# A change to a kernel

A Trainium2 kernel in Tile for eight cores. Each change is traced through the code before it is run; then its result is given, and at the end why.

## The reference

~~~python
import jax, jax.numpy as jnp
from jax import lax
import numpy as np
D_MODEL = 1024
BATCH = 1
SEQ = 2048
DEPTH = 1
CHUNK = 64
HEAD_DIM = 64
N_HEADS_SB = 4
N_HEADS_CH = 8
CONV_CH = 256
CONV_WIDTH = 3
N_PREV_CHUNKS = 8
BAND = (N_PREV_CHUNKS + 1) * CHUNK
REL_CLIP = 128
Q_BLOCK = 128
D_SB = N_HEADS_SB * HEAD_DIM
D_CH = N_HEADS_CH * HEAD_DIM
D_MIX = D_SB + D_CH + CONV_CH
D_IN = 3 * D_SB + 3 * D_CH + 3 * CONV_CH
N_OUT_GROUPS = D_MIX // HEAD_DIM
D_FF = ((8 * D_MODEL // 3 + 255) // 256) * 256
EPS = 1e-6
kernel_name = "hybrid_stickbreak_chunkattn_shortconv_block"
def rmsnorm(x, w):
    xf = x.astype(jnp.float32)
    y = xf * lax.rsqrt(jnp.mean(xf * xf, axis=-1, keepdims=True) + EPS)
    return (y * w.astype(jnp.float32)).astype(x.dtype)
def group_rmsnorm(y, w):
    b, s, _ = y.shape
    yg = y.astype(jnp.float32).reshape(b, s, N_OUT_GROUPS, HEAD_DIM)
    yg = yg * lax.rsqrt(jnp.mean(yg * yg, axis=-1, keepdims=True) + EPS)
    return (yg.reshape(b, s, D_MIX) * w.astype(jnp.float32)).astype(y.dtype)
def to_heads(t):
    b, s, _ = t.shape
    return t.reshape(b, s, -1, HEAD_DIM).transpose(0, 2, 1, 3)
def from_heads(t):
    b, h, s, d = t.shape
    return t.transpose(0, 2, 1, 3).reshape(b, s, h * d)
def stick_breaking_attention(q, k, v):
    b, h, s, d = q.shape
    n = s // Q_BLOCK
    qb = (q.astype(jnp.float32) * (d ** -0.5)).reshape(b, h, n, Q_BLOCK, d)
    kb = k.astype(jnp.float32).reshape(b, h, n, Q_BLOCK, d)
    vb = v.astype(jnp.float32).reshape(b, h, n, Q_BLOCK, d)
    idx = jnp.arange(Q_BLOCK)
    after_mat = (idx[:, None] > idx[None, :]).astype(jnp.float32)
    diag_mask = idx[None, :] < idx[:, None]
    out = jnp.zeros((b, h, n, Q_BLOCK, d), jnp.float32)
    carry = jnp.zeros((b, h, n, Q_BLOCK), jnp.float32)
    for o in range(n):
        z = jnp.einsum('bhnqd,bhnkd->bhnqk', qb[:, :, o:], kb[:, :, :n - o])
        log_rest = jax.nn.log_sigmoid(-z)
        if o == 0:
            log_rest = jnp.where(diag_mask, log_rest, 0.0)
        after = jnp.einsum('bhnqj,js->bhnqs', log_rest, after_mat) + carry[:, :, o:, :, None]
        w = jnp.exp(jax.nn.log_sigmoid(z) + after)
        if o == 0:
            w = jnp.where(diag_mask, w, 0.0)
        out = out.at[:, :, o:].add(jnp.einsum('bhnqk,bhnkd->bhnqd', w, vb[:, :, :n - o]))
        carry = carry.at[:, :, o:].add(jnp.sum(log_rest, axis=-1))
    return out.reshape(b, h, s, d).astype(v.dtype)
def chunked_relpos_attention(q, k, v, rel_bias):
    b, h, s, d = q.shape
    nc = s // CHUNK
    pad = N_PREV_CHUNKS * CHUNK
    qc = (q.astype(jnp.float32) * (d ** -0.5)).reshape(b, h, nc, CHUNK, d)
    kpad = jnp.pad(k, ((0, 0), (0, 0), (pad, 0), (0, 0))).reshape(b, h, nc + N_PREV_CHUNKS, CHUNK, d)
    vpad = jnp.pad(v, ((0, 0), (0, 0), (pad, 0), (0, 0))).reshape(b, h, nc + N_PREV_CHUNKS, CHUNK, d)
    band_idx = jnp.arange(nc)[:, None] + jnp.arange(N_PREV_CHUNKS + 1)[None, :]
    kb = kpad[:, :, band_idx].reshape(b, h, nc, BAND, d).astype(jnp.float32)
    vb = vpad[:, :, band_idx].reshape(b, h, nc, BAND, d).astype(jnp.float32)
    scores = jnp.einsum('bhcqd,bhckd->bhcqk', qc, kb)
    p = jnp.arange(CHUNK)[:, None]
    m = jnp.arange(BAND)[None, :]
    rel = jnp.clip(N_PREV_CHUNKS * CHUNK + p - m, -REL_CLIP, REL_CLIP) + REL_CLIP
    bias = rel_bias.astype(jnp.float32)[:, rel]
    valid = jnp.repeat(band_idx >= N_PREV_CHUNKS, CHUNK, axis=1)
    scores = jnp.where(valid[None, None, :, None, :], scores + bias[None, :, None], -jnp.inf)
    probs = jax.nn.softmax(scores, axis=-1)
    out = jnp.einsum('bhcqk,bhckd->bhcqd', probs, vb)
    return out.reshape(b, h, s, d).astype(v.dtype)
def short_conv_mixer(gate_b, gate_c, xc, conv_w):
    hc = gate_c * xc
    y = lax.conv_general_dilated(
        hc, conv_w[:, None, :].astype(hc.dtype), window_strides=(1,),
        padding=[(CONV_WIDTH - 1, 0)], dimension_numbers=('NWC', 'WIO', 'NWC'),
        feature_group_count=CONV_CH)
    return gate_b * y
def swiglu(x, w_gate, w_up, w_down):
    return (jax.nn.silu(x @ w_gate) * (x @ w_up)) @ w_down
def setup_float32(seed: int = 0) -> dict:
    key = jax.random.key(0)
    ks = jax.random.split(key, 14)
    f32 = jnp.float32
    def gain(k, n):
        return 1.0 + 0.02 * jax.random.normal(k, (DEPTH, n), f32)
    return {
        "x": jax.random.normal(ks[0], (BATCH, SEQ, D_MODEL), f32),
        "attn_norm_w": gain(ks[1], D_MODEL),
        "w_in": jax.random.normal(ks[2], (DEPTH, D_MODEL, D_IN), f32) * D_MODEL ** -0.5,
        "q_norm_w": gain(ks[3], HEAD_DIM),
        "k_norm_w": gain(ks[4], HEAD_DIM),
        "rel_bias": 0.1 * jax.random.normal(ks[5], (DEPTH, N_HEADS_CH, 2 * REL_CLIP + 1), f32),
        "conv_w": jax.random.normal(ks[6], (DEPTH, CONV_WIDTH, CONV_CH), f32) * CONV_WIDTH ** -0.5,
        "out_norm_w": gain(ks[7], D_MIX),
        "w_out": jax.random.normal(ks[8], (DEPTH, D_MIX, D_MODEL), f32) * D_MIX ** -0.5,
        "ffn_norm_w": gain(ks[9], D_MODEL),
        "w_gate": jax.random.normal(ks[10], (DEPTH, D_MODEL, D_FF), f32) * D_MODEL ** -0.5,
        "w_up": jax.random.normal(ks[11], (DEPTH, D_MODEL, D_FF), f32) * D_MODEL ** -0.5,
        "w_down": jax.random.normal(ks[12], (DEPTH, D_FF, D_MODEL), f32) * D_FF ** -0.5,
    }
def reference_float32(x, attn_norm_w, w_in, q_norm_w, k_norm_w, rel_bias, conv_w, out_norm_w,
              w_out, ffn_norm_w, w_gate, w_up, w_down):
    widths = [D_SB] * 3 + [D_CH] * 3 + [CONV_CH] * 3
    split_points = [int(v) for v in np.cumsum(widths)[:-1]]
    for l in range(DEPTH):
        h = rmsnorm(x, attn_norm_w[l])
        proj = h @ w_in[l]
        (q_a, k_a, v_a, q_b, k_b, v_b, g_b, g_c, x_c) = jnp.split(proj, split_points, axis=-1)
        y_sb = from_heads(stick_breaking_attention(to_heads(q_a), to_heads(k_a), to_heads(v_a)))
        qh = rmsnorm(to_heads(q_b), q_norm_w[l])
        kh = rmsnorm(to_heads(k_b), k_norm_w[l])
        y_ch = from_heads(chunked_relpos_attention(qh, kh, to_heads(v_b), rel_bias[l]))
        y_cv = short_conv_mixer(g_b, g_c, x_c, conv_w[l])
        y = group_rmsnorm(jnp.concatenate([y_sb, y_ch, y_cv], axis=-1), out_norm_w[l])
        x = x + y @ w_out[l]
        x = x + swiglu(rmsnorm(x, ffn_norm_w[l]), w_gate[l], w_up[l], w_down[l])
    return x
_drawn_inputs = setup_float32
def setup_float32(seed=0):
    import zlib
    import numpy as np
    out = dict(_drawn_inputs(seed))
    spreads = {}
    factors = {'q_norm_w': 4.525,
     'k_norm_w': 5.723,
     'out_norm_w': 3.726,
     'ffn_norm_w': 5.106,
     'rel_bias': 3.528}
    for name, (base, spread) in spreads.items():
        noise = np.random.default_rng([zlib.crc32(name.encode()), seed]).standard_normal(out[name].shape)
        drawn = base * np.exp(spread * noise) if base else spread * noise
        out[name] = __import__('jax').numpy.asarray(drawn.astype(out[name].dtype))
    for name, factor in factors.items():
        out[name] = (out[name] * factor).astype(out[name].dtype)
    return out
def setup_inputs():
    return {k: jnp.asarray(v).astype(jnp.bfloat16) for k, v in setup_float32(0).items()}
def reference(**inputs):
    out = reference_float32(**{k: v.astype(jnp.float32) for k, v in inputs.items()})
    return jax.tree.map(lambda v: v.astype(jnp.bfloat16), out)
~~~

## The kernel

This version passes the check below.

~~~python
from contextlib import ExitStack
import numpy as np
import concourse.bass as bass
import concourse.tile as tile
from concourse import mybir
from concourse.kernels.custom_comms.operand import get_peer_info
from concourse.libnrt import TRN2_NUM_CORES_PER_NODE, ArmIdentity
ARMS = [ArmIdentity(k, n=TRN2_NUM_CORES_PER_NODE) for k in range(TRN2_NUM_CORES_PER_NODE)]
AT = {a.logical: a.pa for a in ARMS}
BF = mybir.dt.bfloat16
FP = mybir.dt.float32
HF = mybir.dt.float16
AF = mybir.ActivationFunctionType
OP = mybir.AluOpType
AX = mybir.AxisListType
EPS = 1e-6
GROUPS = [list(range(8))]
NEG = -30000.0
def input_shard_spec():
    chip = ("core_a", "core_b", "hbm")
    return {"rel_bias": (None, chip, None), "x": (None, chip, None)}
def kernel(tc, ins, outs):
    nc = tc.nc
    out = outs[0]
    pidg = nc.gpsimd.partition_id()
    def dep(after, before):
        tc.add_manual_dep(
            after.ins, before.ins.name,
            mybir.DependencyInfo(mybir.DependencyClass.NoSync, mybir.DependencyReason.DATA),
            reason="order",
        )
    state = {"load": None, "phase": []}
    def act_phase(name):
        ld = nc.scalar.preload_act_table_set(name)
        for i in state["phase"]:
            dep(ld, i)
        state["load"] = ld
        state["phase"] = [ld]
    def act(*a, **k):
        i = nc.scalar.activation(*a, **k)
        dep(i, state["load"])
        state["phase"].append(i)
        return i
    with (
        tc.sbuf_pool(name="const", bufs=1) as cp,
        tc.sbuf_pool(name="wts", bufs=1) as wp,
        tc.sbuf_pool(name="act", bufs=1) as ap,
        tc.sbuf_pool(name="work", bufs=2) as kp,
        tc.tile_pool(name="dram", bufs=1, space=bass.MemoryType.DRAM) as dp,
        tc.psum_pool(name="ps", bufs=1) as pp,
        tc.manual_schedule(engines={mybir.EngineType.PE, mybir.EngineType.Activation, mybir.EngineType.DVE}),
    ):
        g = nc.gpsimd
        v = nc.vector
        mm = nc.tensor.matmul
        KQ, V0, VW = 384, 384, 132
        HAL = KQ + 2 * VW
        MSG = HAL + 4
        def et(name, dt=FP):
            return pp.tile([128, 512 if dt == FP else 1024], dt, name=name, tag="e", bufs=6)
        def ot(name):
            return pp.tile([128, 512], FP, name=name, tag="o", bufs=2)
        def rows(a):
            return a.rearrange("(r p) -> r p", p=128)
        onw = ins["out_norm_w"]
        prm0 = cp.tile([8, 128], BF, name="prm0")
        prq = cp.tile([1, 128], BF, name="prq")
        prm = cp.tile([32, 128], BF, name="prm")
        prh = cp.tile([1, 128], BF, name="prh")
        rbrow = cp.tile([1, 384], BF, name="rbrow")
        rbt = cp.tile([1, 384], BF, name="rbt")
        ident = cp.tile([128, 128], BF, name="ident")
        identh = cp.tile([128, 128], HF, name="identh")
        zer = cp.tile([128, 512], BF, name="zer")
        v.memset(zer[:], 0.0)
        v.memset(prm[:], 0.0)
        v.memset(rbt[:], 0.0)
        nc.scalar.dma_start(out=prm0[:], in_=rows(ins["attn_norm_w"][0, :]))
        nc.scalar.dma_start(out=prq[:, 0:64], in_=ins["q_norm_w"][0:1, :])
        nc.scalar.dma_start(out=prq[:, 64:128], in_=ins["k_norm_w"][0:1, :])
        act_phase("natural_log_exp_and_others")
        x = ins["x"]
        xr = ap.tile([128, 2, 1024], BF, name="xr")
        for t in range(2):
            nc.sync.dma_start(out=xr[:, t, :], in_=x[0, t * 128:(t + 1) * 128, :])
        table = np.zeros((8, 128, 16), np.float32)
        for c in range(8):
            if c < 7:
                table[c, :, 8 + c + 1] = 1.0
            table[c, :, 1] = float(c % 2)
            table[c, :, 2] = 1.0 - float(c % 2)
            table[c, :, 3] = float((c // 2) % 2)
            table[c, :, 4] = 1.0 - float((c // 2) % 2)
            for i in range(2):
                table[c, 64 + 2 * c + i, 5 + i] = -1.0
                table[c, 96 + 2 * c + i, 5 + i] = -1.0
        tab = nc.inline_tensor(table, name="core_table")
        ct = cp.tile([128, 16], FP, name="ct")
        g.memset(ident[:], 0.0)
        g.affine_select(out=ident[:], in_=ident[:], pattern=[[-1, 128]], compare_op=OP.not_equal, fill=1.0, base=0, channel_multiplier=1)
        v.tensor_copy(out=identh[:], in_=ident[:])
        g.dma_start(out=ct[:], in_=tab[bass.ds(pidg, 1), :, :].rearrange("c p n -> (c p) n"))
        g.dma_start(out=rbrow[0:1, 0:257], in_=ins["rel_bias"][0, 0:1, :])
        g.dma_start(out=prm[8:16, :], in_=rows(ins["ffn_norm_w"][0, :]))
        g.dma_start(out=prm[16:24, :], in_=rows(onw[0, :]))
        g.dma_start(out=prm[24:30, :], in_=ins["conv_w"][0].rearrange("w (r p) -> (w r) p", p=128))
        g.dma_start(out=prh[0:1, 0:64], in_=onw[0:1, bass.ds(pidg * 64 + 256, 64)])
        g.dma_start(out=prh[0:1, 64:128], in_=onw[0:1, bass.ds((pidg // 2) * 64, 64)])
        w_in = ins["w_in"][0].rearrange("(k p) n -> p k n", p=128)
        wi = {}
        def w8(shape, name):
            return wp.tile(shape, BF, name=name, tag="w8", bufs=9)
        def ldw(*parts):
            t = w8([128, 8, 512], "wi")
            o = 0
            for a, n in parts:
                nc.sync.dma_start(out=t[:, :, o:o + n], in_=w_in[:, :, a:a + n])
                for q in range(0, n, 64):
                    wi[a + q] = (t, o + q)
                o += n
        def wcol(k, c0, n):
            t, o = wi[c0]
            return t[:, k, o:o + n]
        ldw((0, 512))
        ldw((768, 256), (1280, 256))
        ldw((1024, 256), (1536, 256))
        ldw((1792, 512))
        ldw((512, 256), (2304, 256))
        ldw((2560, 512))
        anti = cp.tile([128, 128], BF, name="anti")
        blk = cp.tile([128, 128], BF, name="blk")
        wm65 = cp.tile([65, 128], BF, name="wm65")
        negT = cp.tile([128, 128], HF, name="negT")
        dmask = kp.tile([128, 128], FP, name="dmask", tag="b2", bufs=4)
        farm = cp.tile([128, 64], BF, name="farm")
        fark = cp.tile([128, 64], BF, name="fark")
        cw = cp.tile([128, 144], HF, name="cw")
        H = cp.tile([128, 256], BF, name="H")
        def sel(t, base, pat, cm, cmp, fill):
            g.affine_select(out=t[:], in_=t[:], pattern=pat, compare_op=cmp, fill=fill, base=base, channel_multiplier=cm)
        g.memset(anti[:], 0.0)
        sel(anti, -127, [[1, 128]], 1, OP.not_equal, 1.0)
        g.memset(negT[:], -1.0)
        sel(negT, 0, [[-1, 128]], 1, OP.is_ge, 0.0)
        g.memset(dmask[:], 1.0)
        sel(dmask, 0, [[1, 128]], -1, OP.is_gt, 0.0)
        srcA = ap.tile([128, 8, MSG], HF, name="srcA", tag="t8a", bufs=1)
        recvA = ap.tile([128, 8, MSG], HF, name="recvA", tag="t11", bufs=1)
        qa = ap.tile([128, 2048], HF, name="qa")
        ka = ap.tile([128, 2048], HF, name="ka")
        mp = ap.tile([128, 16, 65], BF, name="mp")
        mx = cp.tile([128, 16], FP, name="mx")
        mxd = cp.tile([128, 16], FP, name="mxd")
        g.memset(mp[:], 0.0)
        g.memset(wm65[0:64, :], 1.0 / 64)
        g.memset(wm65[64:65, :], EPS)
        g.memset(farm[0:64, :], 0.0)
        g.memset(farm[64:128, :], NEG)
        g.memset(fark[0:64, :], NEG)
        g.memset(fark[64:128, :], 0.0)
        g.memset(cw[:], 0.0)
        g.memset(cw[:, 64:80], 1.0)
        g.memset(cw[:, 96:112], 1.0)
        v.memset(blk[:], 0.0)
        v.memset(blk[0:64, 0:64], 1.0 / 64)
        v.memset(blk[64:128, 64:128], 1.0 / 64)
        v.memset(mx[:], 3.0e38)
        v.memset(srcA[64:128, :, 256:384], 0.0)
        for t in range(2):
            v.memset(srcA[:, :, V0 + t * VW + 64:V0 + t * VW + 65], 1.0)
            v.memset(srcA[:, :, V0 + t * VW + 129:V0 + t * VW + 132], 0.0)
        g.memset(qa[64:128, :], 0.0)
        g.memset(ka[64:128, :], 0.0)
        g.memset(ka[64:65, :], 1.0)
        cols = cp.tile([128, 40], FP, name="cols")
        nw = cp.tile([128, 8], FP, name="nw")
        pw = et("pw")
        def warm(n, cnt=512):
            for _ in range(n):
                mm(pw[:, 0:cnt], lhsT=zer[:, 0:128], rhs=zer[:, 0:cnt], start=True, stop=True)
        warm(12)
        xT = ap.tile([128, 8, 256], HF, name="xT", tag="t4a", bufs=1)
        def rms_rows(src, n, d, tag):
            junk = kp.tile([128, 1024], BF, name="junk", tag="b2", bufs=4)
            st = kp.tile([128, 4], FP, name="st" + tag, bufs=4)
            h = d // 2
            v.tensor_tensor_reduce(out=junk[0:n, h:d], in0=src[:, h:d], in1=src[:, h:d], scale=1.0 / d, scalar=EPS,
                                   op0=OP.mult, op1=OP.add, accum_out=st[0:n, 3:4])
            act(junk[0:n, 0:h], src[:, 0:h], AF.Square, accum_out=st[0:n, 0:1])
            act(st[0:n, 1:2], st[0:n, 0:1], AF.Ln, bias=st[0:n, 3:4], scale=1.0 / d)
            act(st[0:n, 2:3], st[0:n, 1:2], AF.Exp, scale=-0.5)
            return st[0:n, 2:3]
        def bcol(c0, n, m):
            return cols[:, c0:c0 + n].unsqueeze(2).to_broadcast([128, n, m])
        xss = []
        pt = et("pt", BF)
        nc.tensor.transpose(pt[:, 0:8], prm0[:, :], ident[0:8, 0:8])
        for t in range(2):
            r = rms_rows(xr[:, t, :], 128, 1024, "x")
            xs = kp.tile([128, 1024], HF, name="xs", tag="b2", bufs=4)
            v.tensor_scalar(out=xs[:], in0=xr[:, t, :], scalar1=r, scalar2=None, op0=OP.mult)
            xss.append(xs)
            if t == 0:
                v.tensor_copy(out=nw[:], in_=pt[:, 0:8])
        for t in range(2):
            px = et("px", HF)
            for k in range(8):
                nc.tensor.transpose(px[:, k * 128:(k + 1) * 128], xss[t][:, k * 128:(k + 1) * 128], identh[:])
            warm(3)
            nk = 5
            v.tensor_tensor(out=xT[:, 0:nk, t * 128:(t + 1) * 128], in0=px[:, 0:nk * 128].rearrange("p (k n) -> p k n", k=nk),
                            in1=nw[:, 0:nk].unsqueeze(2).to_broadcast([128, nk, 128]), op=OP.mult)
            for k in range(nk, 8):
                act(xT[:, k, t * 128:(t + 1) * 128], px[:, k * 128:(k + 1) * 128], AF.Copy, scale=nw[:, k:k + 1])
        def mm2(po_, lo, c0, c1):
            for k in range(8):
                for half_, cc_ in ((0, c0), (1, c1)):
                    mm(po_[half_ * 64:half_ * 64 + 64, lo:lo + 256], lhsT=wcol(k, cc_, 64), rhs=xT[:, k, 0:256], start=(k == 0), stop=(k == 7))
        def mm1(po_, lo, c0):
            for k in range(8):
                mm(po_[:, lo:lo + 256], lhsT=wcol(k, c0, 128), rhs=xT[:, k, 0:256], start=(k == 0), stop=(k == 7))
        sA5 = srcA[0:64].rearrange("p (i e u) c -> p i e u c", i=2, e=2)
        pk = et("pk")
        for i in range(2):
            mm1(pk, i * 256, 256 + 128 * i)
        for e in range(2):
            act(sA5[:, :, e, 0, 0:256], pk[e * 64:e * 64 + 64].rearrange("p (i c) -> p i c", i=2), AF.Copy)
        v.tensor_copy(out=sA5[:, :, :, 1, 0:256].rearrange("p i e c -> p (i e) c"), in_=sA5[:, :, :, 0, 0:256].rearrange("p i e c -> p (i e) c"))
        v.tensor_copy(out=srcA[64:128, :, 0:256].rearrange("p s (i c) -> p s i c", i=2),
                      in_=ct[64:128, 5:7].unsqueeze(1).unsqueeze(3).to_broadcast([64, 8, 2, 128]))
        pq = et("pq")
        for i in range(2):
            mm1(pq, i * 256, 128 * i)
        for e in range(2):
            dst = sA5[:, :, e, :, 256:384]
            src = pq[e * 64:e * 64 + 64].rearrange("p (i u c) -> p i u c", i=2, u=2)
            if e == 0:
                v.tensor_scalar(out=dst, in0=src, scalar1=0.125, scalar2=None, op0=OP.mult)
            else:
                act(dst, src, AF.Copy, scale=0.125)
        def exchange(recv, src, acquire=None):
            with tc.collective(replica_groups=GROUPS, shared_outs=[recv], sems=1) as cc:
                inc = cc.remote_dma_broadcast_einops(recv, src, remote_sem=cc.sems[0], rearrange="R p S c -> S p R c")
                cc.wait_inc(cc.sems[0], inc, acquire=[recv])
        exchange(recvA[:, :, 0:KQ], srcA[:, :, 0:KQ])
        ptq = et("ptq", BF)
        nc.tensor.transpose(ptq[:, 0:1], prq[:, :], ident[0:1, 0:1])
        wqk = cp.tile([128, 1], FP, name="wqk")
        v.tensor_scalar(out=wqk[0:64, :], in0=ptq[0:64, 0:1], scalar1=0.125, scalar2=None, op0=OP.mult)
        v.tensor_copy(out=wqk[64:128, :], in_=ptq[64:128, 0:1])
        srcB = ap.tile([128, 8, 256], HF, name="srcB", tag="t4b", bufs=1)
        recvB = ap.tile([128, 8, 256], HF, name="recvB")
        pend = []
        def qk_norm():
            pb_, sq_, p_ = pend.pop(0)
            pm = et("pm")
            mm(pm[:], lhsT=blk[:], rhs=sq_[:], start=True, stop=True)
            rs = kp.tile([128, 512], FP, name="rs", tag="rs", bufs=2)
            act(rs[:], pm[:], AF.Ln, bias=EPS)
            act(rs[:], rs[:], AF.Exp, scale=-0.5)
            v.scalar_tensor_tensor(out=srcB[:, p_ * 2:p_ * 2 + 2, :].rearrange("p s c -> p (s c)"), in0=pb_[:],
                                   scalar=wqk[:, 0:1], in1=rs[:], op0=OP.mult, op1=OP.mult)
        for piece in range(4):
            pb = et("pb")
            for s in range(2):
                S = piece * 2 + s
                mm2(pb, s * 256, 768 + 64 * S, 1280 + 64 * S)
            sq = kp.tile([128, 512], BF, name="sq", tag="P", bufs=5)
            act(sq[:], pb[:], AF.Square)
            if pend:
                qk_norm()
            pend.append((pb, sq, piece))
            if piece == 1:
                rbc = cp.tile([1, 1], FP, name="rbc")
                v.tensor_copy(out=rbc[:], in_=rbrow[0:1, 256:257])
                v.tensor_scalar(out=rbt[0:1, 0:257], in0=rbrow[0:1, 0:257], scalar1=rbc[:, 0:1], scalar2=None, op0=OP.subtract)
                rbd = dp.tile([1, 384], BF, name="rbd")
                nc.sync.dma_start(out=rbd[:], in_=rbt[:])
                rbv = rbd[:]
                nc.sync.dma_start(out=H[:], in_=bass.AP(rbv.tensor, rbv.offset + 1, [[1, 128], [1, 256]]))
        vt = [srcA[:, :, V0 + t * VW:V0 + (t + 1) * VW] for t in range(2)]
        pvc = []
        for t in range(2):
            pc_ = et("pvc")
            for k in range(8):
                mm(pc_[:], lhsT=xT[:, k, t * 128:(t + 1) * 128], rhs=wcol(k, 1792, 512), start=(k == 0), stop=(k == 7))
            pvc.append(pc_)
            if t == 0:
                qk_norm()
                exchange(recvB[:], srcB[:])
                act_phase("softplus")
                Me = cp.tile([128, 128], HF, name="Me")
                Mo = cp.tile([128, 128], HF, name="Mo")
                Ne = cp.tile([128, 128], BF, name="Ne")
                No = cp.tile([128, 128], BF, name="No")
                v.tensor_scalar(out=Me[:], in0=dmask[:], scalar1=ct[:, 2:3], scalar2=ct[:, 1:2], op0=OP.mult, op1=OP.add)
                v.tensor_scalar(out=Mo[:], in0=dmask[:], scalar1=ct[:, 1:2], scalar2=None, op0=OP.mult)
                v.tensor_scalar(out=Ne[:], in0=Me[:], scalar1=1.0, scalar2=-NEG, op0=OP.subtract, op1=OP.mult)
                v.tensor_scalar(out=No[:], in0=Mo[:], scalar1=1.0, scalar2=-NEG, op0=OP.subtract, op1=OP.mult)
                MM, NM = (Me, Mo), (Ne, No)
            v.tensor_copy(out=vt[t][:, :, 0:64], in_=pc_[:].rearrange("p (s d) -> p s d", s=8))
        sbs = ExitStack()
        sbp = sbs.enter_context(tc.sbuf_pool(name="sb", bufs=1))
        pC = [ot("pC") for b in range(2)]
        for b in range(2):
            mm(pC[b][:], lhsT=zer[:, 0:128], rhs=zer[:], start=True, stop=False)
        def kA(kb):
            return recvA[:, kb // 2, (kb % 2) * 128:(kb % 2) * 128 + 128]
        def qA(lo_j, hi_j):
            return recvA[:, lo_j:hi_j, 256:384]
        sp = {}
        cpend = []
        def carry():
            kb, lo_j, hi_j = cpend.pop(0)
            b = lo_j // 4
            mm(pC[b][:, (lo_j - 4 * b) * 128:(hi_j - 4 * b) * 128], lhsT=cw[:, 16 - kb:144 - kb], rhs=sp[kb][:, (lo_j - kb // 2) * 128:(hi_j - kb // 2) * 128],
               start=False, stop=(kb == 0))
        def sb1(kb, lo_j, hi_j):
            j0 = kb // 2
            n = (hi_j - lo_j) * 128
            pz = et("pz")
            mm(pz[:, 0:n], lhsT=kA(kb), rhs=qA(lo_j, hi_j), start=True, stop=True)
            if kb not in sp:
                sp[kb] = sbp.tile([128, (8 - j0) * 128], HF, name=f"sp{kb}")
            o = (lo_j - j0) * 128
            act(sp[kb][:, o:o + n], pz[:, 0:n], AF.Softplus)
            if lo_j == j0:
                g.tensor_tensor(out=sp[kb][:, 0:128], in0=sp[kb][:, 0:128], in1=MM[kb % 2][:], op=OP.mult)
            cpend.append((kb, lo_j, hi_j))
            if len(cpend) > 4:
                carry()
        pieces = []
        for kb in range(15, -1, -1):
            j0 = kb // 2
            if j0 < 4:
                pieces += [(kb, 4, 8), (kb, j0, 4)]
            else:
                pieces += [(kb, j0, 8)]
        def sbn(n):
            for _ in range(n):
                if pieces:
                    sb1(*pieces.pop(0))
        sbn(2)
        for t in range(2):
            pvs = et("pvs")
            for k in range(8):
                mm(pvs[:, 0:256], lhsT=xT[:, k, t * 128:(t + 1) * 128], rhs=wcol(k, 512, 256), start=(k == 0), stop=(k == 7))
            v.tensor_copy(out=vt[t][:, :, 65:129].rearrange("p (h u) d -> p h u d", u=2),
                          in_=pvs[:, 0:256].rearrange("p (h d) -> p h d", h=4).unsqueeze(2).to_broadcast([128, 4, 2, 64]))
            sbn(2)
        pth = et("pth", BF)
        nc.tensor.transpose(pth[:, 0:1], prh[:, :], ident[0:1, 0:1])
        ptc = et("ptc", BF)
        nc.tensor.transpose(ptc[:, 0:32], prm[:, :], ident[0:32, 0:32])
        v.tensor_copy(out=cols[:, 0:31], in_=ptc[:, 0:31])
        v.tensor_copy(out=cols[:, 31:32], in_=pth[:, 0:1])
        v.tensor_tensor(out=cols[0:64, 32:33], in0=cols[0:64, 31:32], in1=ct[0:64, 2:3], op=OP.mult)
        v.tensor_tensor(out=cols[0:64, 33:34], in0=cols[0:64, 31:32], in1=ct[0:64, 1:2], op=OP.mult)
        v.tensor_tensor(out=cols[64:128, 34:35], in0=cols[64:128, 31:32], in1=ct[64:128, 4:5], op=OP.mult)
        v.tensor_tensor(out=cols[64:128, 35:36], in0=cols[64:128, 31:32], in1=ct[64:128, 3:4], op=OP.mult)
        yc = ap.tile([128, 2, 256], BF, name="yc")
        sqc = kp.tile([128, 512], BF, name="sqc", tag="sqc", bufs=1)
        ycf = kp.tile([128, 512], FP, name="ycf", tag="ycf", bufs=1)
        hcs = {}
        def conv1(c):
            pg, px_ = et("pg"), et("pxc")
            for p_, c0 in ((pg, 2560), (px_, 2816)):
                for k in range(8):
                    mm(p_[:, 0:256], lhsT=wcol(k, c0 + c * 128, 128), rhs=xT[:, k, :], start=(k == 0), stop=(k == 7))
            gc = kp.tile([128, 256], FP, name="gc", tag="b2", bufs=4)
            act(gc[:], pg[:, 0:256], AF.Copy)
            hc = kp.tile([128, 258], FP, name="hc", tag="hc", bufs=2)
            v.tensor_tensor(out=hc[:, 2:258], in0=px_[:, 0:256], in1=gc[:], op=OP.mult)
            v.tensor_tensor(out=srcA[:, :, HAL + 2 * c:HAL + 2 * c + 2], in0=hc[:, 256:258].unsqueeze(1).to_broadcast([128, 8, 2]),
                            in1=ct[:, 8:16].unsqueeze(2).to_broadcast([128, 8, 2]), op=OP.mult)
            hcs[c] = hc
        def conv2(c):
            hc = hcs[c]
            pgb = et("pgb")
            for k in range(8):
                mm(pgb[:, 0:256], lhsT=wcol(k, 2304 + c * 128, 128), rhs=xT[:, k, :], start=(k == 0), stop=(k == 7))
            v.tensor_reduce(out=hc[:, 0:2], in_=recvA[:, :, HAL + 2 * c:HAL + 2 * c + 2].rearrange("p r c -> p c r"), axis=AX.X, op=OP.add)
            cv = kp.tile([128, 256], FP, name="cv", tag="cv", bufs=1)
            v.tensor_scalar(out=cv[:], in0=hc[:, 0:256], scalar1=cols[:, 24 + c:25 + c], scalar2=None, op0=OP.mult)
            v.scalar_tensor_tensor(out=cv[:], in0=hc[:, 1:257], scalar=cols[:, 26 + c:27 + c], in1=cv[:], op0=OP.mult, op1=OP.add)
            v.scalar_tensor_tensor(out=cv[:], in0=hc[:, 2:258], scalar=cols[:, 28 + c:29 + c], in1=cv[:], op0=OP.mult, op1=OP.add)
            hcs[c] = cv
            v.tensor_tensor(out=ycf[:, c * 256:(c + 1) * 256], in0=pgb[:, 0:256], in1=hcs[c][:], op=OP.mult)
            act(sqc[:, c * 256:(c + 1) * 256], ycf[:, c * 256:(c + 1) * 256], AF.Square)
        mrow = []
        dg = {}
        def rowneg():
            q0 = mrow.pop(0)
            pr = et("pr")
            for i in range(4):
                mm(pr[0:65, i * 128:(i + 1) * 128], lhsT=mp[:, q0 + i, :], rhs=ident[:], start=True, stop=True)
            v.tensor_copy(out=qa[64:65, q0 * 128:q0 * 128 + 512], in_=pr[64:65, :])
        def ch1(t):
            if t % 4 == 0:
                dg["d"] = et("pD")
            pD = dg["d"]
            d0 = (t % 4) * 128
            lo = max(0, t - 4)
            off = 4 - (t - lo)
            qt = qa[:, t * 128:(t + 1) * 128]
            if t > 0:
                pS = et("pS")
                mm(pS[:, off * 128:512], lhsT=qt, rhs=ka[:, lo * 128:t * 128], start=True, stop=False)
                if t >= 4:
                    mm(pS[:, 0:64], lhsT=ident[:], rhs=farm[:], start=False, stop=False)
                mm(pS[:, 384:512], lhsT=H[:, 128:256], rhs=anti[:], start=False, stop=True)
            mm(pD[:, d0:d0 + 128], lhsT=qt, rhs=ka[:, t * 128:(t + 1) * 128], start=True, stop=False)
            mm(pD[:, d0:d0 + 128], lhsT=H[:, 0:128], rhs=anti[:], start=False, stop=True)
            if t > 0:
                v.tensor_reduce(out=mx[:, t:t + 1], in_=pS[:, off * 128:512], axis=AX.X, op=OP.max, negate=True)
            if t % 4 == 3:
                q0 = t - 3
                v.tensor_reduce(out=mxd[:, q0:q0 + 4], in_=pD[:].rearrange("p (i c) -> p i c", i=4), axis=AX.X, op=OP.max, negate=True)
                v.tensor_tensor(out=mp[:, q0:q0 + 4, 64:65], in0=mx[:, q0:q0 + 4].unsqueeze(2), in1=mxd[:, q0:q0 + 4].unsqueeze(2), op=OP.min)
                mrow.append(q0)
            elif t % 4 == 1 and mrow:
                rowneg()
        v.memset(H[0:64, 0:64], NEG)
        v.tensor_copy(out=qa[0:64, :], in_=recvB[0:64, :, :].rearrange("p r c -> p (r c)"))
        v.tensor_copy(out=ka[0:64, :], in_=recvB[64:128, :, :].rearrange("p r c -> p (r c)"))
        conv1(0)
        sbn(1)
        conv1(1)
        exchange(recvA[:, :, V0:MSG], srcA[:, :, V0:MSG])
        sbn(1)
        extra = {5: lambda: conv2(0), 7: lambda: conv2(1)}
        for t in range(11):
            ch1(t)
            sbn(2)
            if t in extra:
                extra[t]()
        sbn(24)
        while cpend:
            carry()
        act_phase("natural_log_exp_and_others")
        wo = wp.tile([128, 8, 1024], BF, name="wo")
        g.tensor_copy(out=wo[:, :, 0:1], in_=recvB[:, :, 0:1])
        nc.sync.dma_start(out=wo[:], in_=ins["w_out"][0].rearrange("(r p) n -> p r n", p=128))
        wgv = ins["w_gate"][0].rearrange("(k p) n -> p k n", p=128)
        wuv = ins["w_up"][0].rearrange("(k p) n -> p k n", p=128)
        fw = []
        for f2 in range(11):
            t = w8([128, 8, 2, 256], "fw")
            if f2 < 9:
                g.tensor_copy(out=t[:, 0, :, 0:1], in_=recvB[:, 0:2, 0:1])
            nc.sync.dma_start(out=t[:, :, 0, :], in_=wgv[:, :, f2 * 256:(f2 + 1) * 256])
            nc.sync.dma_start(out=t[:, :, 1, :], in_=wuv[:, :, f2 * 256:(f2 + 1) * 256])
            fw.append(t)
        wdv = ins["w_down"][0].rearrange("(k p) n -> p k n", p=128)
        wd = []
        for a in range(0, 22, 4):
            n = min(4, 22 - a)
            t = w8([128, 4, 1024], "wd")
            nc.sync.dma_start(out=t[:, 0:n, :], in_=wdv[:, a:a + n, :])
            wd.append(t)
        def split(b):
            js = slice(b * 4, b * 4 + 4)
            tmp = kp.tile([128, 512], HF, name="ctmp", tag="P", bufs=5)
            act(tmp[96:112, :], pC[b][96:112, :], AF.Copy)
            v.tensor_copy(out=recvA[64:80, js, 256:384], in_=pC[b][64:80, :].rearrange("p (j c) -> p j c", j=4))
            v.tensor_tensor(out=recvA[96:112, js, 256:384], in0=pC[b][96:112, :].rearrange("p (j c) -> p j c", j=4),
                            in1=tmp[96:112, :].rearrange("p (j c) -> p j c", j=4), op=OP.subtract)
        srcC = ap.tile([128, 8, 256], BF, name="srcC", tag="t4a", bufs=1)
        recvC = ap.tile([128, 8, 256], BF, name="recvC")
        recvS = ap.tile([128, 8, 128], BF, name="recvS")
        srcS = ap.tile([128, 8, 128], BF, name="srcS")
        po = {}
        so = {}
        def chunk_item(gi, n_, kb, last):
            q0 = gi * 4
            t0, t1 = max(kb, q0), min(kb + 4, q0 + 3)
            n = (t1 - t0 + 1) * 128
            c0 = (t0 - q0) * 128
            def front():
                pT = et("pT")
                lst = [(0, n, ka[:, kb * 128:(kb + 1) * 128], qa[:, t0 * 128:t0 * 128 + n])]
                b1 = min(kb + 1, t1)
                if b1 >= t0:
                    nb = (b1 - t0 + 1) * 128
                    h0 = (t0 - kb) * 128
                    lst.append((0, nb, anti[:], H[:, h0:h0 + nb]))
                if kb + 4 <= t1:
                    f0 = (kb + 4 - t0) * 128 + 64
                    lst.append((f0, f0 + 64, ident[:], fark[:]))
                for i, (lo, hi, l, r) in enumerate(lst):
                    mm(pT[:, lo:hi], lhsT=l, rhs=r, start=(i == 0), stop=(i == len(lst) - 1))
                P = kp.tile([128, 512], HF, name="P", tag="P", bufs=5)
                act(P[:, 0:n], pT[:, 0:n], AF.Exp)
                return P
            def back(P):
                if n_ == 0:
                    po[gi] = et("po")
                mm(po[gi][0:65, c0:c0 + n], lhsT=recvA[:, kb // 2, V0 + (kb % 2) * VW:V0 + (kb % 2) * VW + 65], rhs=P[:, 0:n], start=(n_ == 0), stop=last)
                if last:
                    sqo = kp.tile([65, 512], BF, name="sqo", tag="sqo", bufs=2)
                    act(sqo[:], po[gi][0:65, :], AF.Square)
                    later.append([2, lambda: chunk_norm(gi, sqo)])
            return front, back
        def chunk_norm(gi, sqo):
            pmo = et("pmo")
            mm(pmo[:], lhsT=wm65[:], rhs=sqo[:], start=True, stop=True)
            rso = kp.tile([128, 512], FP, name="rso", tag="rs", bufs=2)
            act(rso[0:64, :], pmo[0:64, :], AF.Ln)
            act(rso[0:64, :], rso[0:64, :], AF.Exp, scale=-0.5)
            for e in range(2):
                v.scalar_tensor_tensor(out=srcC[e * 64:e * 64 + 64, gi * 2:gi * 2 + 2, :].rearrange("p s c -> p (s c)"), in0=po[gi][0:64, :],
                                       scalar=cols[0:64, 32 + e:33 + e], in1=rso[0:64, :], op0=OP.mult, op1=OP.mult)
            if gi == 3:
                exchange(recvC[:], srcC[:])
        def sb_item(kb, lo_j, hi_j):
            j0 = kb // 2
            ja = max(j0, lo_j)
            n = (hi_j - ja) * 128
            def front():
                pE = et("pE")
                mm(pE[:, 0:n], lhsT=kA(kb), rhs=qA(ja, hi_j), start=True, stop=False)
                if ja == j0:
                    mm(pE[:, 0:128], lhsT=ident[:], rhs=NM[kb % 2][:], start=False, stop=False)
                mm(pE[:, 0:n], lhsT=negT[:], rhs=sp[kb][:, (ja - j0) * 128:(hi_j - j0) * 128], start=False, stop=True)
                W = kp.tile([128, 512], HF, name="W", tag="P", bufs=5)
                act(W[:, 0:n], pE[:, 0:n], AF.Exp)
                return W
            def back(W):
                b = lo_j // 4
                if kb == 2 * hi_j - 1:
                    so[b] = ot("oS")
                    mm(so[b][:], lhsT=zer[:, 0:128], rhs=zer[:], start=True, stop=False)
                vb = V0 + (kb % 2) * VW + 1
                mm(so[b][:, (ja - lo_j) * 128:(hi_j - lo_j) * 128], lhsT=recvA[:, kb // 2, vb:vb + 128], rhs=W[:, 0:n], start=False, stop=(kb == 0))
                if kb == 0:
                    sqs = kp.tile([128, 512], BF, name="sqs", tag="sqo", bufs=2)
                    act(sqs[:], so[b][:], AF.Square)
                    later.append([2, lambda: sb_norm(b, sqs)])
            return front, back
        def sb_norm(b, sqs):
            pms = et("pms")
            mm(pms[:], lhsT=blk[:], rhs=sqs[:], start=True, stop=True)
            rss = kp.tile([128, 512], FP, name="rss", tag="rs", bufs=2)
            act(rss[64:128, :], pms[64:128, :], AF.Ln, bias=EPS)
            act(rss[64:128, :], rss[64:128, :], AF.Exp, scale=-0.5)
            for e in range(2):
                v.scalar_tensor_tensor(out=srcS[e * 64:e * 64 + 64, b * 4:b * 4 + 4].rearrange("p s c -> p (s c)"), in0=so[b][64:128, :],
                                       scalar=cols[64:128, 34 + e:35 + e], in1=rss[64:128, :], op0=OP.mult, op1=OP.mult)
        def conv_norm():
            pmc = et("pmc")
            mm(pmc[:], lhsT=blk[:], rhs=sqc[:], start=True, stop=True)
            rsc = kp.tile([128, 512], FP, name="rsc", tag="rs", bufs=2)
            act(rsc[:], pmc[:], AF.Ln, bias=EPS)
            act(rsc[:], rsc[:], AF.Exp, scale=-0.5)
            for c in range(2):
                v.scalar_tensor_tensor(out=yc[:, c, :], in0=ycf[:, c * 256:(c + 1) * 256], scalar=cols[:, 22 + c:23 + c],
                                       in1=rsc[:, c * 256:(c + 1) * 256], op0=OP.mult, op1=OP.mult)
        ci, s1, s0 = [], [], []
        for gi in range(4):
            q0 = gi * 4
            kbs = [q0] + [kb for kb in range(max(0, q0 - 4), q0 + 4) if kb != q0]
            for n_, kb in enumerate(kbs):
                ci.append(chunk_item(gi, n_, kb, n_ == len(kbs) - 1))
        for kb in range(15, -1, -1):
            s1.append(sb_item(kb, 4, 8))
        for kb in range(7, -1, -1):
            s0.append(sb_item(kb, 0, 4))
        items = ci[:12]
        for a, b in zip(ci[12:], s1):
            items += [a, b]
        items += s0
        later = [[1, lambda: ch1(11)], [2, lambda: ch1(12)], [3, lambda: split(1)], [4, lambda: ch1(13)], [5, lambda: split(0)],
                 [6, lambda: ch1(14)], [7, lambda: ch1(15)], [9, rowneg], [11, conv_norm]]
        live = []
        while mrow:
            rowneg()
        def step():
            for l in later:
                l[0] -= 1
            while later and later[0][0] <= 0:
                later.pop(0)[1]()
        for f, b in items:
            live.append((b, f()))
            if len(live) > 2:
                bb, w = live.pop(0)
                bb(w)
                step()
        for bb, w in live:
            bb(w)
        yC = ap.tile([128, 4, 256], BF, name="yC")
        rC = recvC[:].rearrange("p (i e) c -> p i e c", e=2)
        v.tensor_tensor(out=yC[:], in0=rC[:, :, 0, :], in1=rC[:, :, 1, :], op=OP.add)
        py = {}
        for t in range(2):
            tok = slice(t * 128, (t + 1) * 128)
            for b in range(2):
                py[t, b] = et("py")
            passes = [(yc[:, c, tok], wo[:, 6 + c, :]) for c in range(2)]
            passes += [(ident[:], xr[:, t, :])]
            passes += [(yC[:, i, tok], wo[:, 2 + i, :]) for i in range(4)]
            for i, (l, w) in enumerate(passes):
                for b in range(2):
                    mm(py[t, b][:], lhsT=l, rhs=w[:, b * 512:(b + 1) * 512], start=(i == 0), stop=False)
                if t == 0 and i == 2:
                    while later:
                        later.pop(0)[1]()
        exchange(recvS[:], srcS[:])
        yS = ap.tile([128, 2, 256], BF, name="yS")
        rS = recvS[:].rearrange("p (i e t) c -> p i e t c", i=2, e=2)
        v.tensor_tensor(out=yS[:].rearrange("p i (t c) -> p i t c", t=2), in0=rS[:, :, 0, :, :], in1=rS[:, :, 1, :, :], op=OP.add)
        sbs.close()
        ffs = ExitStack()
        fp = ffs.enter_context(tc.sbuf_pool(name="ffn", bufs=2, reuse_waits="tile"))
        x1 = ap.tile([128, 2, 1024], FP, name="x1", tag="t8a", bufs=1)
        hT = ap.tile([128, 2, 8, 128], BF, name="hT", tag="t4b", bufs=1)
        sts, hss = [], []
        pw = ot("pw2")
        def fnorm(t):
            st = sts[t]
            v.tensor_tensor(out=st[:, 2:3], in0=st[:, 0:1], in1=st[:, 1:2], op=OP.add)
            act(st[:, 2:3], st[:, 2:3], AF.Ln, bias=EPS, scale=1.0 / 1024)
            act(st[:, 3:4], st[:, 2:3], AF.Exp, scale=-0.5)
            hs = kp.tile([128, 1024], BF, name="hs", tag="b2", bufs=4)
            v.tensor_scalar(out=hs[:, 0:512], in0=py[t, 0][:], scalar1=st[:, 3:4], scalar2=None, op0=OP.mult)
            if t == 0:
                v.tensor_scalar(out=hs[:, 512:1024], in0=py[t, 1][:], scalar1=st[:, 3:4], scalar2=None, op0=OP.mult)
            else:
                act(hs[:, 512:1024], py[t, 1][:], AF.Copy, scale=st[:, 3:4])
            hss.append(hs)
        def ftrans(t):
            for b in range(2):
                phx = et("phx", BF)
                for k in range(4):
                    nc.tensor.transpose(phx[:, k * 128:(k + 1) * 128], hss[t][:, b * 512 + k * 128:b * 512 + (k + 1) * 128], ident[:])
                v.tensor_tensor(out=hT[:, t, b * 4:b * 4 + 4, :], in0=phx[:, 0:512].rearrange("p (k n) -> p k n", k=4),
                                in1=bcol(8 + b * 4, 4, 128), op=OP.mult)
        for t in range(2):
            tok = slice(t * 128, (t + 1) * 128)
            st = kp.tile([128, 4], FP, name="stf", bufs=2)
            sts.append(st)
            for b in range(2):
                for i in range(2):
                    mm(py[t, b][:], lhsT=yS[:, i, tok], rhs=wo[:, i, b * 512:(b + 1) * 512], start=False, stop=(i == 1))
                junk = kp.tile([128, 512], BF, name="junkf", tag="P", bufs=5)
                act(junk[:], py[t, b][:], AF.Square, accum_out=st[:, b:b + 1])
            if t == 0:
                fnorm(0)
        warm(5)
        ftrans(0)
        fnorm(1)
        warm(2)
        act_phase("silu_and_others")
        aT = ap.tile([128, 22, 256], BF, name="aT", tag="t11", bufs=1)
        pfs = {}
        NS = 2
        def gate_up(f, t=None):
            if f not in pfs:
                pfs[f] = ot("pf") if f < NS else et("pf")
            pf = pfs[f]
            for j in range(2):
                for k in range(8):
                    w = fw[f // 2][:, k, j, (f % 2) * 128:(f % 2) * 128 + 128]
                    if t is None:
                        mm(pf[:, j * 256:(j + 1) * 256], lhsT=w, rhs=hT[:, :, k, :], start=(k == 0), stop=(k == 7))
                    else:
                        mm(pf[:, j * 256 + t * 128:j * 256 + (t + 1) * 128], lhsT=w, rhs=hT[:, t, k, :], start=(k == 0), stop=(k == 7))
        def swish(f):
            sg = kp.tile([128, 256], FP, name="sg", tag="rs", bufs=2)
            act(sg[:], pfs[f][:, 0:256], AF.Silu)
            v.tensor_tensor(out=aT[:, f, :], in0=pfs[f][:, 256:512], in1=sg[:], op=OP.mult)
        NS = 2
        for f in range(NS):
            gate_up(f, 0)
        ftrans(1)
        for t in range(2):
            for b in range(2):
                v.tensor_copy(out=x1[:, t, b * 512:(b + 1) * 512], in_=py[t, b][:])
        for f in range(NS):
            gate_up(f, 1)
            swish(f)
        for f in range(NS, 22):
            gate_up(f)
            swish(f)
        ov = out[0].rearrange("(r t p) n -> t p r n", r=8, t=2)
        pieces = [(0, 0, 512), (0, 512, 512), (1, 0, 512), (1, 512, 384), (1, 896, 128)]
        evs = [w8([128, 8, n], "ev") for t, c, n in pieces[:3]]
        ev3 = fp.tile([128, 8, 384], BF, name="ev3", bufs=1)
        ev4 = fp.tile([128, 8, 128], BF, name="ev4", bufs=1)
        evs += [ev3, ev4]
        yos = []
        for t, c, n in pieces:
            pd = et("pd")
            for f in range(22):
                mm(pd[:, 0:n], lhsT=aT[:, f, t * 128:(t + 1) * 128], rhs=wd[f // 4][:, f % 4, c:c + n], start=(f == 0), stop=(f == 21))
            yo = kp.tile([128, n], BF, name="yo%d" % c, tag="P", bufs=5)
            v.tensor_tensor(out=yo[:], in0=pd[:, 0:n], in1=x1[:, t, c:c + n], op=OP.add)
            yos.append(yo)
        with tc.collective(replica_groups=GROUPS, shared_outs=[e[:] for e in evs], sems=5) as cc:
            for arm in tc.SwitchCoreId([mybir.EngineType.Pool, mybir.EngineType.SP], n=TRN2_NUM_CORES_PER_NODE):
                rank = arm.logical % 8
                base = arm.logical - rank
                if rank:
                    to = get_peer_info(arm.pa, AT[base])
                    for i, yo in enumerate(yos):
                        cc.remote_dma(evs[i][:, rank, :], yo[:], remote_sem=cc.sems[i], pid=to.peer_pid,
                                      routing_id=to.peer_routing_id, dma_engine_mask=to.peer_dma_mask)
                else:
                    cc.wait_entry_barrier(synchronizes=[e[:] for e in evs])
                    inc = sum(get_peer_info(AT[base + r], arm.pa).peer_dma_mask.bit_count() for r in range(1, 8))
                    for i, (t, c, n) in enumerate(pieces):
                        cc.wait_inc(cc.sems[i], inc, acquire=[evs[i][:]])
                        nc.sync.dma_start(out=ov[t, :, 0:1, c:c + n], in_=yos[i][:].unsqueeze(1))
                        nc.sync.dma_start(out=ov[t, :, 1:8, c:c + n], in_=evs[i][:, 1:8, :])
        ffs.close()
~~~

## The check

Each version is built for the chip and then run in the instruction-level simulator with its race detector on. The run must end, and the outputs must be finite and agree with the reference within bounds. A version can fail by a data race, a semaphore race, a deadlock, NaN or inf, wrong values, a read of memory that it has not written, or a refusal by the build. The simulator fills memory that was never written with NaN and refuses most reads of bytes that still belong to an earlier tile. Tile gives a tile its slot at its first write; tiles of one tag take their slots in the order in which the code first writes them, while other ready work may be reordered; a deadlock over slots is found when the kernel is built.

## Change 1, to the kernel above

~~~diff
--- before.py
+++ after.py
@@ -22,7 +22,6 @@
 def kernel(tc, ins, outs):
     nc = tc.nc
     out = outs[0]
-    pidg = nc.gpsimd.partition_id()
     def dep(after, before):
         tc.add_manual_dep(
             after.ins, before.ins.name,
@@ -72,17 +71,18 @@
         ident = cp.tile([128, 128], BF, name="ident")
         identh = cp.tile([128, 128], HF, name="identh")
         zer = cp.tile([128, 512], BF, name="zer")
+        g.memset(ident[:], 0.0)
+        g.affine_select(out=ident[:], in_=ident[:], pattern=[[-1, 128]], compare_op=OP.not_equal, fill=1.0, base=0, channel_multiplier=1)
         v.memset(zer[:], 0.0)
         v.memset(prm[:], 0.0)
         v.memset(rbt[:], 0.0)
-        nc.scalar.dma_start(out=prm0[:], in_=rows(ins["attn_norm_w"][0, :]))
-        nc.scalar.dma_start(out=prq[:, 0:64], in_=ins["q_norm_w"][0:1, :])
-        nc.scalar.dma_start(out=prq[:, 64:128], in_=ins["k_norm_w"][0:1, :])
         act_phase("natural_log_exp_and_others")
         x = ins["x"]
         xr = ap.tile([128, 2, 1024], BF, name="xr")
         for t in range(2):
             nc.sync.dma_start(out=xr[:, t, :], in_=x[0, t * 128:(t + 1) * 128, :])
+        nc.sync.dma_start(out=prm0[:], in_=rows(ins["attn_norm_w"][0, :]))
+        pidg = g.partition_id()
         table = np.zeros((8, 128, 16), np.float32)
         for c in range(8):
             if c < 7:
@@ -96,16 +96,11 @@
                 table[c, 96 + 2 * c + i, 5 + i] = -1.0
         tab = nc.inline_tensor(table, name="core_table")
         ct = cp.tile([128, 16], FP, name="ct")
-        g.memset(ident[:], 0.0)
-        g.affine_select(out=ident[:], in_=ident[:], pattern=[[-1, 128]], compare_op=OP.not_equal, fill=1.0, base=0, channel_multiplier=1)
         v.tensor_copy(out=identh[:], in_=ident[:])
         g.dma_start(out=ct[:], in_=tab[bass.ds(pidg, 1), :, :].rearrange("c p n -> (c p) n"))
+        g.dma_start(out=prq[:, 0:64], in_=ins["q_norm_w"][0:1, :])
+        g.dma_start(out=prq[:, 64:128], in_=ins["k_norm_w"][0:1, :])
         g.dma_start(out=rbrow[0:1, 0:257], in_=ins["rel_bias"][0, 0:1, :])
-        g.dma_start(out=prm[8:16, :], in_=rows(ins["ffn_norm_w"][0, :]))
-        g.dma_start(out=prm[16:24, :], in_=rows(onw[0, :]))
-        g.dma_start(out=prm[24:30, :], in_=ins["conv_w"][0].rearrange("w (r p) -> (w r) p", p=128))
-        g.dma_start(out=prh[0:1, 0:64], in_=onw[0:1, bass.ds(pidg * 64 + 256, 64)])
-        g.dma_start(out=prh[0:1, 64:128], in_=onw[0:1, bass.ds((pidg // 2) * 64, 64)])
         w_in = ins["w_in"][0].rearrange("(k p) n -> p k n", p=128)
         wi = {}
         def w8(shape, name):
@@ -161,31 +156,31 @@
         g.memset(cw[:], 0.0)
         g.memset(cw[:, 64:80], 1.0)
         g.memset(cw[:, 96:112], 1.0)
-        v.memset(blk[:], 0.0)
-        v.memset(blk[0:64, 0:64], 1.0 / 64)
-        v.memset(blk[64:128, 64:128], 1.0 / 64)
-        v.memset(mx[:], 3.0e38)
-        v.memset(srcA[64:128, :, 256:384], 0.0)
-        for t in range(2):
-            v.memset(srcA[:, :, V0 + t * VW + 64:V0 + t * VW + 65], 1.0)
-            v.memset(srcA[:, :, V0 + t * VW + 129:V0 + t * VW + 132], 0.0)
         g.memset(qa[64:128, :], 0.0)
         g.memset(ka[64:128, :], 0.0)
         g.memset(ka[64:65, :], 1.0)
+        g.dma_start(out=prm[8:16, :], in_=rows(ins["ffn_norm_w"][0, :]))
+        g.dma_start(out=prm[16:24, :], in_=rows(onw[0, :]))
+        g.dma_start(out=prm[24:30, :], in_=ins["conv_w"][0].rearrange("w (r p) -> (w r) p", p=128))
+        g.dma_start(out=prh[0:1, 0:64], in_=onw[0:1, bass.ds(pidg * 64 + 256, 64)])
+        g.dma_start(out=prh[0:1, 64:128], in_=onw[0:1, bass.ds((pidg // 2) * 64, 64)])
         cols = cp.tile([128, 40], FP, name="cols")
         nw = cp.tile([128, 8], FP, name="nw")
         pw = et("pw")
         def warm(n, cnt=512):
             for _ in range(n):
                 mm(pw[:, 0:cnt], lhsT=zer[:, 0:128], rhs=zer[:, 0:cnt], start=True, stop=True)
-        warm(12)
+        warm(9)
         xT = ap.tile([128, 8, 256], HF, name="xT", tag="t4a", bufs=1)
-        def rms_rows(src, n, d, tag):
+        def rms_sq(src, n, d, tag):
             junk = kp.tile([128, 1024], BF, name="junk", tag="b2", bufs=4)
             st = kp.tile([128, 4], FP, name="st" + tag, bufs=4)
             h = d // 2
             v.tensor_tensor_reduce(out=junk[0:n, h:d], in0=src[:, h:d], in1=src[:, h:d], scale=1.0 / d, scalar=EPS,
                                    op0=OP.mult, op1=OP.add, accum_out=st[0:n, 3:4])
+            return st, junk
+        def rms_rows(src, n, d, st, junk):
+            h = d // 2
             act(junk[0:n, 0:h], src[:, 0:h], AF.Square, accum_out=st[0:n, 0:1])
             act(st[0:n, 1:2], st[0:n, 0:1], AF.Ln, bias=st[0:n, 3:4], scale=1.0 / d)
             act(st[0:n, 2:3], st[0:n, 1:2], AF.Exp, scale=-0.5)
@@ -195,8 +190,9 @@
         xss = []
         pt = et("pt", BF)
         nc.tensor.transpose(pt[:, 0:8], prm0[:, :], ident[0:8, 0:8])
-        for t in range(2):
-            r = rms_rows(xr[:, t, :], 128, 1024, "x")
+        sqx = [rms_sq(xr[:, t, :], 128, 1024, "x") for t in range(2)]
+        for t in range(2):
+            r = rms_rows(xr[:, t, :], 128, 1024, *sqx[t])
             xs = kp.tile([128, 1024], HF, name="xs", tag="b2", bufs=4)
             v.tensor_scalar(out=xs[:], in0=xr[:, t, :], scalar1=r, scalar2=None, op0=OP.mult)
             xss.append(xs)
@@ -219,6 +215,14 @@
         def mm1(po_, lo, c0):
             for k in range(8):
                 mm(po_[:, lo:lo + 256], lhsT=wcol(k, c0, 128), rhs=xT[:, k, 0:256], start=(k == 0), stop=(k == 7))
+        v.memset(blk[:], 0.0)
+        v.memset(blk[0:64, 0:64], 1.0 / 64)
+        v.memset(blk[64:128, 64:128], 1.0 / 64)
+        v.memset(mx[:], 3.0e38)
+        v.memset(srcA[64:128, :, 256:384], 0.0)
+        for t in range(2):
+            v.memset(srcA[:, :, V0 + t * VW + 64:V0 + t * VW + 65], 1.0)
+            v.memset(srcA[:, :, V0 + t * VW + 129:V0 + t * VW + 132], 0.0)
         sA5 = srcA[0:64].rearrange("p (i e u) c -> p i e u c", i=2, e=2)
         pk = et("pk")
         for i in range(2):
~~~

### Trace

1. The hunks, in order.
 - The top `pidg = nc.gpsimd.partition_id()` is removed.
 - `ident`'s memset and `affine_select` move up on GpSimd. The three ScalarE DMAs go: `prm0` to the sync queue after `xr`, `prq` to GpSimd. `pidg = g.partition_id()` now follows the `prm0` load.
 - The old `ident` pair is removed. The `prq` DMAs enter after `ct`, and five GpSimd DMAs (`prm` three times, `prh` twice) leave.
 - The VectorE memsets of `blk`, `mx` and `srcA` leave. The five DMAs reappear after the `ka` memsets. `warm(12)` becomes `warm(9)`. `rms_rows` is split into `rms_sq` and `rms_rows`.
 - The x loop first calls `rms_sq` for both t, touching tags "b2" (bufs 4) and "stx" (bufs 4).
 - The VectorE memsets reappear after `mm1` is defined, before `sA5`.

2. Names and `pidg`. The first use is `g.dma_start(out=ct[:], in_=tab[bass.ds(pidg, 1), ...` and the new definition stands above it; the other two uses, in the `prh` loads, are lower still. `g = nc.gpsimd` is the first line inside the `with`, so `g.partition_id()` names the same engine as before. The final `SwitchCoreId` does not use `pidg`. The definition now falls inside `manual_schedule`, but that list holds PE, Activation and DVE, not Pool. The register is made and consumed on one engine. Closed.

3. `ident` and `identh`. `ident = cp.tile(...)` stands three lines above the moved memset. `v.tensor_copy(out=identh[:], in_=ident[:])` still follows both GpSimd writes in code, so Tile records it as a reader of `affine_select`. `ident` is also read by `nc.tensor.transpose(pt[:, 0:8], prm0[:, :], ident[0:8, 0:8])`, later. The memset-to-`affine_select` pair is on one engine; the Trainium skill on GPSIMD warns that consecutive Pool instructions are no barrier between cores. Each instruction here covers all 128 partitions from 0, so core k rereads its own 16 partitions, and Tile tracks the dependency besides. Closed.

4. `prm0` and `prq`. `prm0` is [8,128] BF, and `rows(...)` of 1024 elements gives [8,128] BF; there is no cast and no transpose, so the sync queue may carry it. `prq` is loaded as two [1,64] BF parts without cast, legal on GpSimd. Are all bytes written before a read? `prm0` rows 0–7 are complete before `pt`. `prq[:, 0:64]` and `[:, 64:128]` fill the row that `ptq` transposes, after the first exchange in code. Those loads precede the exchange's Pool work in code and depend on nothing but inputs. Moving queues does not weaken ordering, since the reader waits on DMA completion through Tile. On ScalarE, `act_phase` attached no dependency to the removed DMAs, because `state["phase"]` was empty. Closed.

5. `prm` and `prh`. `v.memset(prm[:], 0.0)` stays at the top, before all three loads in code. The rows are 8:16, 16:24 and 24:30; rows 0–7, 30 and 31 stay zero. The transpose `ptc` reads all 32 rows and is far below, after the score pieces begin. `prh` gets 0:64 and 64:128 before `pth`. In code these now stand after `ka[64:65, :]`; their only foreign dependency is the early VectorE memset of `prm`, so Pool cannot be held by something that itself needs Pool. Closed.

6. Moved VectorE memsets: who reads first?
 - `blk` is first read in `qk_norm`, called in the piece loop at piece 1, below.
 - `mx` is first written by `ch1` and read in its t = 3 call. Column 0 keeps 3.0e38 because t = 0 skips the `pS` reduction. The memset is still earlier in VectorE code order.
 - `srcA[64:128, :, 256:384]` must be zero before `exchange(recvA[:, :, 0:KQ], srcA[:, :, 0:KQ])`; the memset comes before `pk`, hence before it. Columns 0:256 of the upper half come from the `ct[64:128, 5:7]` copy, the lower half from `pk` and `pq`.
 - The ones and zeros use V0 = 384: columns 448 and 513–515 for t = 0, 580 and 645–647 for t = 1. They are needed by the second exchange of `srcA`. `vt` writes 0:64 and 65:129 only, so neither overwrites the other.
 The name `t` is reused as a loop variable; the next uses set it again. No reader was passed over. These memsets depend on no exchange, so VectorE does not stall. `srcA` is the first tile of "t8a", and `x1` is written much later. Closed.

7. The "b2" tag. Code order of first writes was dmask, junk0, xs0, junk1, xs1. It is now dmask, junk0, junk1, xs0, xs1. Four slots: does the fifth tile have a way in? `dmask` is held until `Me` and `Mo`, inside the `pvc` loop, later on VectorE than `xs1`. Waiting for that slot would deadlock, so a different one must be free.
 By hand: VectorE runs reduce0, reduce1, xs0, `nw` copy, xs1. ScalarE runs Square0, Ln0, Exp0, Square1, Ln1, Exp1. Slots: dmask, junk0, junk1, xs0. junk0's last access is Square0 and junk1's is Square1. xs1 needs Exp1's result, which follows both, so both junk slots are released by work xs1 already needs. Square1 waits on junk1's slot and `xr`, behind Exp0 in ScalarE's order. No cycle.
 A strict rotation would instead hand slot 0 to xs1, but in the old order too the fifth tile is xs1 and dmask the oldest; that scheme would have refused the version that passes, so it does not apply. The next user, `gc`, comes after the transposes have released xs0 and xs1. Closed.

8. `rms_sq` and `rms_rows`. The call `rms_rows(xr[:, t, :], 128, 1024, *sqx[t])` expands to src, n, d, st, junk, matching the signature and the returned `(st, junk)`. `h = d // 2` is set in both. The reduction writes `junk[:, 512:1024]` and `st[:, 3:4]`; ScalarE writes `junk[:, 0:512]` and `st[:, 0:1]`. `Ln` takes `bias=st[:, 3:4]`, the upper half mean plus EPS, with scale 1/1024 on the lower half sum. That is the same arithmetic. Two "stx" tiles live at once against four bufs. The operands are SBUF and unchanged in dtype. Closed.

9. `warm(9)`. `pw` is still first written here, from `zer`, and `warm(3)` rewrites it later. Each matmul has start=True, so a smaller count leaves no state behind. First-write order of tag "e" (pw, pt, px, px, pk) is unchanged. Closed; only time is affected.

10. Weighing. Every moved write still precedes its first reader in code, and the queue changes use legal plain copies. The riskiest new access is junk1's earlier claim of a "b2" slot, with xs1 as the fifth tile; it is closed by `act(junk[0:n, 0:h], src[:, 0:h], AF.Square, ...)`, which ends junk's life before the scalar that xs1 needs. The smaller residual is `partition_id` emitted inside the scheduled region, where it stays ahead of its Pool users. The forecast is that the version passes.

Verdict before the run: it passes the check (chance of passing: 91 in 100).

### Result

The version passed the check.

## Why change 1 passed

A near version gave wrong values:

~~~text
AssertionError: relative error 9.837583e-01 > 2e-2
assert 0.9837583350504088 < 0.02
~~~

From that version to this one (the hunks that bear on the fault; 5 others are left out):

~~~diff
--- before.py
+++ after.py
@@ -75,4 +75,6 @@
         g.affine_select(out=ident[:], in_=ident[:], pattern=[[-1, 128]], compare_op=OP.not_equal, fill=1.0, base=0, channel_multiplier=1)
         v.memset(zer[:], 0.0)
+        v.memset(prm[:], 0.0)
+        v.memset(rbt[:], 0.0)
         act_phase("natural_log_exp_and_others")
         x = ins["x"]
@@ -210,6 +216,4 @@
             for k in range(8):
                 mm(po_[:, lo:lo + 256], lhsT=wcol(k, c0, 128), rhs=xT[:, k, 0:256], start=(k == 0), stop=(k == 7))
-        v.memset(prm[:], 0.0)
-        v.memset(rbt[:], 0.0)
         v.memset(blk[:], 0.0)
         v.memset(blk[0:64, 0:64], 1.0 / 64)
~~~

Change 1 moves the three `prm` loads, which fill rows 8:16, 16:24 and 24:30, below the `ka` memsets. The break would come if the whole-tile clear landed after them. `v.memset(prm[:], 0.0)` stays at the top, earlier in code than every load, and it prevents this. Tile orders two writes of the same bytes as the code writes them, so the last write is the load.

In the near version that memset stood after `mm1`, later in code than the loads. The loads were moved too, in hunks not printed here, but both their places precede `mm1`, so the memset's place decides. The memset was ordered after the loads and left zeros.

`ptc` then put zeros in `cols[:, 0:31]`. The FFN gain `bcol(8 + b * 4, 4, 128)` is zero, so `hT` and the FFN term vanish. The conv weights and the `cols[:, 22 + c:23 + c]` gains are zero as well. `cols[:, 31:32]` comes from `prh` and survives. The result is finite, so the message is a relative error of 9.837583e-01 and not NaN. The split of that error over the lost terms was not run. The rule, program order between overlapping writes, comes from Tile's dependency tracking.

The memset of `rbt` moved too, but it preceded the `tensor_scalar` into `rbt` in both versions and is harmless.

The trace in hindsight. The forecast was right. Step 5 decided it, with "stays at the top, before all three loads in code"; the near run confirms that this order matters. One phrase in step 6 is false: "`mx` is first written by `ch1`". The first write is `v.memset(mx[:], 3.0e38)`; `ch1` writes columns from t = 1 on. Step 8's "the upper half mean plus EPS" is inexact: with `scale=1.0 / d` the accumulator holds the upper half's sum over 1024 plus EPS, which is what the step's "same arithmetic" needs.

Recounted and correct: columns 448, 513–515, 580 and 645–647, the `prm` rows, and the "b2" order of dmask, junk0, junk1, xs0, xs1. Step 7 rests partly on an inference about slot choice from the passing version. The pass settles that "b2" builds without deadlock and that `partition_id` works at its new place in the simulator; the chip was not run.

To carry over. When loads into slices of a tile, or the memset that clears the whole tile, are moved, check that the clear still precedes every load in code: Tile keeps the written order and will faithfully wipe loaded data without an error.
